# A change to a kernel

A Trainium2 kernel in Tile for eight cores. Each change is traced through the code before it is run; then its result is given, and at the end why.

## The inputs

From the reference program:

~~~python
D_MODEL = 1024
BATCH = 1
SEQ = 256
DEPTH = 2
CTX_LEN = 256
GRID_W = 64
EPS = 1e-6
CONV_W = D_MODEL // 4
CONV_K = 31
MLSTM_DH = 64
MLSTM_W = D_MODEL // 4
MLSTM_HEADS = MLSTM_W // MLSTM_DH
MLSTM_CHUNK = 64
DIFF_DH = 64
DIFF_DV = 2 * DIFF_DH
DIFF_W = D_MODEL // 2
DIFF_HEADS = DIFF_W // DIFF_DV
MIX_W = CONV_W + MLSTM_W + DIFF_W
Q_BLOCK = 128
ROPE_BASE = 10000.0
AXIS_ROT = DIFF_DH // 2
IN_SIZES = (2 * CONV_W, MLSTM_W, MLSTM_W, MLSTM_W, MLSTM_W, 4 * MLSTM_HEADS, 2 * DIFF_HEADS * DIFF_DH, 2 * DIFF_HEADS * DIFF_DH, DIFF_W)
IN_W = sum(IN_SIZES)
PEER_HEADS = 8
PEER_DK = 128
N_KEYS = 128
N_EXPERTS = N_KEYS * N_KEYS
PEER_TOPK = 16
TOKEN_BLOCK = 128
kernel_name = "hybrid_conv_mlstm_diffattn_peer_block"
_drawn_inputs = setup_float32
def setup_float32(seed: int = 0) -> dict:
    key = jax.random.key(0)
    ks = jax.random.split(key, 24)
    f32 = jnp.float32
    def nrm(k, shape, scale):
        return jax.random.normal(k, shape, f32) * scale
    gate_offset = jnp.array([0.0, 3.0, 0.0, 3.0], f32)[None, :, None]
    return {
        "x": nrm(ks[0], (BATCH, SEQ, D_MODEL), 1.0),
        "c": nrm(ks[1], (BATCH, D_MODEL), 1.0),
        "ctx": nrm(ks[2], (BATCH, CTX_LEN, D_MODEL), 1.0),
        "c_ctx": nrm(ks[3], (D_MODEL,), 1.0),
        "ada_w": nrm(ks[4], (DEPTH, D_MODEL, 6 * D_MODEL), 0.5 * D_MODEL ** -0.5),
        "ada_b": nrm(ks[5], (DEPTH, 6 * D_MODEL), 0.02),
        "norm1_g": 1.0 + nrm(ks[6], (DEPTH, D_MODEL), 0.02),
        "norm2_g": 1.0 + nrm(ks[7], (DEPTH, D_MODEL), 0.02),
        "w_in": nrm(ks[8], (DEPTH, D_MODEL, IN_W), D_MODEL ** -0.5),
        "conv_w": nrm(ks[9], (DEPTH, CONV_K, 1, CONV_W), CONV_K ** -0.5),
        "conv_b": nrm(ks[10], (DEPTH, CONV_W), 0.02),
        "conv_ln_g": 1.0 + nrm(ks[11], (DEPTH, CONV_W), 0.02),
        "conv_ln_b": nrm(ks[12], (DEPTH, CONV_W), 0.02),
        "mlstm_gate_b": gate_offset + nrm(ks[13], (DEPTH, 4, MLSTM_HEADS), 0.5),
        "mlstm_norm_g": 1.0 + nrm(ks[14], (DEPTH, MLSTM_DH), 0.02),
        "diff_lambda": nrm(ks[15], (DEPTH, 4, DIFF_DH), 0.1),
        "diff_norm_g": 1.0 + nrm(ks[16], (DEPTH, DIFF_DV), 0.02),
        "w_out": nrm(ks[17], (DEPTH, MIX_W, D_MODEL), MIX_W ** -0.5),
        "peer_wq": nrm(ks[18], (DEPTH, D_MODEL, PEER_HEADS * PEER_DK), D_MODEL ** -0.5),
        "peer_keys": nrm(ks[19], (DEPTH, PEER_HEADS, 2, N_KEYS, PEER_DK // 2), (PEER_DK // 2) ** -0.5),
        "peer_u": nrm(ks[20], (DEPTH, N_EXPERTS, D_MODEL), D_MODEL ** -0.5),
        "peer_v": nrm(ks[21], (DEPTH, N_EXPERTS, D_MODEL), PEER_HEADS ** -0.5),
        "final_g": 1.0 + nrm(ks[22], (D_MODEL,), 0.02),
    }
def setup_float32(seed=0):
    import zlib
    import numpy as np
    out = dict(_drawn_inputs(seed))
    spreads = {}
    factors = {'norm1_g': 5.138,
     'norm2_g': 4.378,
     'conv_b': 7.519,
     'conv_ln_g': 8.0,
     'conv_ln_b': 8.0,
     'mlstm_norm_g': 8.0,
     'diff_lambda': 8.0,
     'diff_norm_g': 7.298,
     'final_g': 2.828}
    for name, (base, spread) in spreads.items():
        noise = np.random.default_rng([zlib.crc32(name.encode()), seed]).standard_normal(out[name].shape)
        drawn = base * np.exp(spread * noise) if base else spread * noise
        out[name] = jnp.asarray(drawn.astype(out[name].dtype))
    for name, factor in factors.items():
        out[name] = (out[name] * factor).astype(out[name].dtype)
    return out
def setup_inputs():
    return {k: jnp.asarray(v).astype(jnp.bfloat16) for k, v in setup_float32(0).items()}
~~~

## The kernel

This version passes the check below. Parts that the changes do not touch are left out, as marked.

~~~python
import math
import numpy as np
import ml_dtypes
from concourse import mybir
import concourse.bass as bass
from concourse.kernels.custom_comms.mesh import (
    tile_mesh_allgather_device,
    tile_mesh_alltoall_device,
)
A = mybir.AluOpType
AF = mybir.ActivationFunctionType
AX = mybir.AxisListType
f32 = mybir.dt.float32
bf = mybir.dt.bfloat16
f16 = mybir.dt.float16
# ... lines 16 to 31 left out
def host_consts():
    c = {}
    fl = np.zeros((8, 128, 40), np.float32)
# ... lines 35 to 37 left out
    for r in range(8):
        h, s = r // 2, r % 2
        ff, fb = float(s == 0), float(s == 1)
        fl[r, :, 0] = ff
        fl[r, :, 1] = fb
        fl[r, :, 2] = (p // 32 == r % 4)
        fl[r, :, 3] = (p // 64 == h % 2)
        fl[r, :, 4] = -ff / 32
        fl[r, :, 5] = -fb / 32
        fl[r, :, 6 + 2 * s * 4 + h] = 1.0
        fl[r, :, 22 + (2 * s + 1) * 4 + h] = 1.0
        em[r] = (p[:, None] % 32 == p[None, :] % 32) * (p[None, :] // 32 == r % 4)
        for j in range(2):
            src = 128 * j + p[:, None]
            t = np.arange(256)[None, :]
            ok = (src <= t) if s == 0 else (src >= t)
            mk[r, :, j, :] = np.where(ok, 0.0, -1e30)
    c["fl"] = fl
# ... lines 56 to 72 left out
    for a0, na, nb in CAND:
        for a in range(a0, a0 + na):
            for b in range(nb):
# ... lines 76 to 79 left out
    pk = np.concatenate([c["fl"], rep8(c["rope"]), rep8(c["swp"]), w(rep8(c["code"])), w(c["em"]), w(c["mk"])], -1)
# ... lines 81 to 88 left out
def _kernel(tc, ins, outs):
    nc = tc.nc
    V, S, T, G = nc.vector, nc.scalar, nc.tensor, nc.gpsimd
    hc = host_consts()
    con = {k: nc.inline_tensor(v, name="cst_" + k) for k, v in hc.items()}
    ld = nc.sync.dma_start
    with tc.sbuf_pool(name="cp", bufs=1) as C, tc.sbuf_pool(name="wp", bufs=1) as W, \
# ... lines 96 to 99 left out
        def pu(dt=f32, w=512):
            return PS.tile([128, w], dt, name="pu", tag="pu", bufs=2)
        def fr(dt=f32, w=512):
            return F.tile([128, w], dt, name="fr", tag="fr")
        def fh(dt=f32, w=256):
            return F.tile([128, w], dt, name="fh", tag="fh", bufs=14)
        def sm(w, dt=f32):
            nb = w * (4 if dt in (f32, i32) else 2)
            return M.tile([128, w], dt, name="sm%d" % nb, tag="sm%d" % nb)
        def wt(shape, dt, name, tag, bufs=None):
            return W.tile(shape, dt, name=name, tag=tag, **({"bufs": bufs} if bufs else {}))
# ... lines 111 to 129 left out
        def a2a(src):
            send([src], rearrange="R P S F -> S P R F")
        modT = [None, None]
        def mod_begin(l):
            modT[l] = C.tile([128, 48, 2], f32, name="modT%d" % l)
# ... lines 135 to 137 left out
        crow = C.tile([16, 128], bf, name="crow")
        nc.scalar.dma_start(out=crow[0:8, :], in_=ins["c_ctx"][:].rearrange("(k p) -> k p", p=128))
        nc.scalar.dma_start(out=crow[8:16, :], in_=ins["c"][:, :].rearrange("o (k p) -> (o k) p", p=128))
        cwr = C.tile([32, 2, 32], bf, name="cwr")
        G.memset(cwr[:], 0.0)
        ident = C.tile([128, 128], bf, name="ident")
        nc.scalar.dma_start(out=ident[:], in_=con["id"][:, :])
        xin = M.tile([64, 1024], bf, name="xin", tag="ust", bufs=3)
        ada = {}
        gb = C.tile([128, 32], bf, name="gb")
        dl = C.tile([128, 512], bf, name="dl")
        def load_ada(l, q, gate=None):
            t = wt([128, 4, 768], bf, "ada", "GR", 2)
# ... lines 151 to 153 left out
            ld(out=t[:], in_=ins["ada_w"][l, 512 * q:512 * q + 512, :].rearrange("(k p) c -> p k c", p=128))
        load_ada(0, 0)
        ld(out=xin[0:32, :], in_=ins["ctx"][0, :, :])
        ld(out=xin[32:64, :], in_=ins["x"][0, :, :])
        load_ada(0, 1)
        pid = nc.sync.partition_id()
        rows = C.tile([98, 128], bf, name="rows")
        G.memset(rows[:], 0.0)
        zer1 = C.tile([128, 1], f32, name="zer1")
        G.memset(zer1[:], 0.0)
        eps = C.tile([128, 1], f32, name="eps")
        G.memset(eps[:], 1e-6)
        onesb = C.tile([128, 128], bf, name="onesb")
        G.memset(onesb[:], 1.0 / 128)
        one1 = C.tile([128, 1], f32, name="one1")
        G.memset(one1[:], 1.0)
        RO = {}
        pos = [0]
        def addrows(key, ap2d, eng=G):
# ... lines 173 to 178 left out
        abr = C.tile([12, 128], bf, name="abr")
        G.dma_start(out=abr[:], in_=ins["ada_b"][:, :].rearrange("l (k p) -> (l k) p", p=128))
# ... lines 181 to 186 left out
        G.dma_start(out=rows[64:66, 0:32], in_=ins["conv_b"][:, :])
        RO["cb"] = 64
        G.dma_start(out=rows[96:98, 0:64], in_=ins["mlstm_norm_g"][:, :])
        RO["mng"] = 96
        wins = [None, None]
        NWC = 560
        head = pid // 2
        def load_win(l):
            w = slot9([128, 8, NWC], bf, "win", ("W0", "B2b")[l])
            wi = ins["w_in"]
            def part(c0, start, n, reps=1, step=0):
                if reps == 1:
                    src = wi[l, :, bass.ds(start, n) if not isinstance(start, int) else slice(start, start + n)]
                    ld(out=w[:, :, c0:c0 + n], in_=src.rearrange("(k p) c -> p k c", p=128))
# ... lines 201 to 207 stand in the diff
            wins[l] = w
            def rest(gate=None):
                if gate is not None:
                    gate(w[0:1, 0, 320:321])
                part(320, head * 128 + 2576, 128)
                part(448, pid * 32, 32, 2, 256)
                part(512, pid * 32 + 1280, 32)
            return rest
        flt = C.tile([128, 40], f32, name="flt")
        fl = flt[:]
        ld(out=flt[:], in_=con["pk"][bass.ds(pid, 1), :, 0:40].rearrange("o p k -> (o p) k"))
        win_rest = load_win(0)
        wifs = [None, None]
        def make_wif(l):
            tg = fh()
            tv = tg[:, 0:256].rearrange("p (k q c) -> p k q c", q=2, c=16)
            for q in range(2):
                V.tensor_tensor(tv[:, :, q], wins[l][:, :, 544:560],
                                bc(fl[:, 6 + 16 * q:22 + 16 * q].unsqueeze(1), [128, 8, 16]), A.mult)
            ws = sm(16)
            V.tensor_reduce(ws[:].rearrange("p (k q) -> p k q", q=2), tv, AX.X, A.add)
            wif = wt([128, 8, 128], bf, "wif", "wif")
            G.tensor_copy(wif[:].rearrange("p k (q c) -> p k q c", q=2),
                          bc(ws[:].rearrange("p (k q) -> p k q", q=2).unsqueeze(3), [128, 8, 2, 64]))
            wifs[l] = wif
        pkt = C.tile([128, 1054], f32, name="pkt")
        rope = pkt[:, 40:552].rearrange("p (z t) -> p z t", z=2)
        swp = pkt[:, 552:680]
        code = pkt[:, 680:734].bitcast(i32)
        em = pkt[:, 734:798].bitcast(bf)
        mkt = pkt[:, 798:1054].bitcast(bf).rearrange("p (j t) -> p j t", j=2)
        def after(ap):
            return lambda dst: G.tensor_copy(dst, ap)
        keyr = [None, None]
        def load_keys(l, gate=None):
            keyr[l] = wt([128, 8, 2, 64], bf, "keyr", "keyr")
            if gate is not None:
                gate(keyr[l][0:1, 0, 0, 0:1])
            for p_ in range(2):
                ld(out=keyr[l][:, :, p_, :], in_=ins["peer_keys"][l, :, p_, :, :].rearrange("h n d -> n h d"))
        wo = [None, None]
        wq = {}
        def load_wo(l, gate=None):
            a = wt([128, 4, 1024], bf, "woa", "B2a")[:]
            if l == 0:
                b = slot9([128, 4, 1024], bf, "wob", "B2b")
            else:
                b = wt([128, 4, 1024], bf, "wob", "X2")[:]
# ... lines 256 to 258 left out
            for q in range(4):
                ld(out=wo[l][q // 2][:, 2 * (q % 2):2 * (q % 2) + 2, :],
                   in_=ins["w_out"][l, 256 * q:256 * q + 256, :].rearrange("(k p) c -> p k c", p=128))
        def load_wq(l, gate=None):
            for q in range(2):
                t = wt([128, 4, 1024], bf, "wq", WQ_TAG[l][q])
                if gate is not None and q == 0:
                    gate(t[0:1, 0, 0:1])
                for z in range(2):
                    r0 = 512 * q + 256 * z
                    ld(out=t[:, 2 * z:2 * z + 2, :],
# ... lines 270 to 275 left out
        def load_v(l, q, gate=None):
            t = wt([128, 16, 256], bf, "Vw", V_TAG[l][q])
            if gate is not None:
                gate(t[0:1, 0, 0:1])
            for z in range(2):
                ld(out=t[:, 8 * z:8 * z + 8, :],
# ... lines 282 to 288 left out
        def u_load(l, upto):
            while uld[l] < min(upto, 16):
                i = uld[l]
                st = M.tile([128, 1024], bf, name="ust", tag="ust", bufs=3)
                ld(out=st[:], in_=ins["peer_u"][l, 128 * i:128 * i + 128, :])
                ust[l, i] = st[:]
                uld[l] += 1
        def u_load4(l, tag, gate=None):
            i = uld[l]
            ublk.update(range(i, i + 4))
            st = wt([128, 4, 1024], bf, "ustx", tag)
            if gate is not None:
                gate(st[0:1, 0, 0:1])
            for z in range(2):
                r0 = 128 * i + 256 * z
                ld(out=st[:, 2 * z:2 * z + 2, :],
# ... lines 305 to 308 left out
        def u_fill(l, n, engs="VS"):
            for _ in range(n):
# ... lines 311 to 313 left out
                if UT[l] is None:
                    UT[l] = wt([128, 8, 2048], bf, "UT", "UT")
                u_load(l, i + 1)
                unext[l] += 1
                pt = pu(bf, 1024)
                for k in range(8):
                    T.transpose(pt[:, 128 * k:128 * k + 128], ust[l, i][:, 128 * k:128 * k + 128], ident[:])
                dst = UT[l][:, :, 128 * i:128 * i + 128]
                src = pt[:].rearrange("p (k j) -> p k j", k=8)
                if engs[i % len(engs)] == "V":
                    V.tensor_copy(dst, src)
                else:
                    S.activation(dst, src, AF.Copy)
                if i not in ublk:
                    u_load(l, uld[l] + 1)
        cp_ = pu(bf, 1024)
        T.transpose(cp_[:, 0:16], crow[:], ident[0:16, 0:16])
        cT = C.tile([128, 16], f32, name="cT")
        V.tensor_copy(cT[:], cp_[:, 0:16])
        abT = C.tile([128, 12], f32, name="abT")
        sg = C.tile([128, 16], f32, name="sg")
        S.activation(sg[:], cT[:], AF.Exp, scale=-1.0)
        V.tensor_scalar(sg[:], sg[:], 1.0, None, A.add)
        V.reciprocal(sg[:], sg[:])
        V.tensor_tensor(sg[:], sg[:], cT[:], A.mult)
        s4 = C.tile([128, 4, 8], f16, name="s4")
        sgv = sg[:].rearrange("p (v k) -> p v k", v=2)
        V.tensor_copy(s4[:, 0:2, :], sgv)
        V.tensor_tensor(s4[:, 2:4, :], sgv, s4[:, 0:2, :], A.subtract)
        xT = C.tile([128, 2, 8, 32], f32, name="xT")
        xp = pu(bf, 1024)
        for k in range(8):
            T.transpose(xp[:, 64 * k:64 * k + 64], xin[:, 128 * k:128 * k + 128], ident[0:64, 0:64])
        V.tensor_copy(xT[:].rearrange("p h k u -> p k h u"), xp[:, 0:512].rearrange("p (k h u) -> p k h u", k=8, h=2))
        ion = C.tile([128, 128], i32, name="ion")
        G.iota(ion[:], pattern=[[1, 128]], base=0, channel_multiplier=0)
        ix = C.tile([128, 128, 8], f16, name="ix")
        G.tensor_copy(ix[:], bc(ion[:].unsqueeze(2), [128, 128, 8]))
        bd = C.tile([128, 128], bf, name="bd")
        G.memset(bd[:], 0.0)
        G.memset(bd[0:64, 0:64], 1.0 / 64)
# ... lines 355 to 364 stand in the diff
        G.tensor_copy(id16[:], ident[:])
        vec = C.tile([128, 98], f32, name="vec")
        def vcol(key, l, n):
            return vec[:, RO[key] + l * n:RO[key] + (l + 1) * n]
        def rsq(out, in_, scale, n):
            t = sm(n)
            S.activation(t[:], in_, AF.Ln, scale=scale, bias=eps[:])
            S.activation(out, t[:], AF.Exp, scale=-0.5)
        def pstat(xv, nh, eng="S"):
            NT = 32 * nh
            sq = fr(bf, 1024)
# ... lines 376 to 380 left out
            pss = pu()
# ... lines 382 to 390 left out
        modc = [C.tile([128, 6, 2], f32, name="mod%d" % l) for l in range(2)]
        def mod_mm(l):
            pm = pu()
            for ct in range(6):
                for k in range(8):
                    T.matmul(pm[:, 4 * ct:4 * ct + 4], lhsT=ada[l, k // 4][:, k % 4, 128 * ct:128 * ct + 128],
                             rhs=s4[:, :, k], start=(k == 0), stop=(k == 7))
            mod = modc[l]
            pv = pm[:, 0:24].rearrange("p (c v) -> p c v", v=4)
            V.tensor_tensor(mod[:], pv[:, :, 0:2], bc(abT[:, 6 * l:6 * l + 6].unsqueeze(2), [128, 6, 2]), A.add)
            V.tensor_tensor(mod[:], pv[:, :, 2:4], mod[:], A.add)
            gather([mod[:].rearrange("p c v -> p (c v)")])
        def warm(n):
            b = pu()
            for _ in range(n):
                T.matmul(b[:].rearrange("p (a b) -> p a b", b=8), lhsT=id16[:], rhs=ix[:, 0:64, :], start=True, stop=True)
        def mchunk(l, m):
            return modT[l][:, 8 * m:8 * m + 8, :].rearrange("p k v -> p v k")
        A1 = [None, None]
        A2 = [None, None]
        def make_A(l, which=(0, 1)):
            for q, (nm, lst, m) in enumerate((("n1", A1, 1), ("n2", A2, 4))):
                if q not in which:
                    continue
                t = C.tile([128, 2, 8], f32, name="A_%s%d" % (nm, l))
                V.scalar_tensor_tensor(t[:], mchunk(l, m), 1.0, bc(vcol(nm, l, 8).unsqueeze(1), [128, 2, 8]),
# ... lines 417 to 431 stand in the diff
        V.tensor_copy(rows[64:66, 32:128].rearrange("p (g c) -> p g c", g=3), bc(rows[64:66, 0:32].unsqueeze(1), [2, 3, 32]))
        V.tensor_copy(rows[96:98, 64:128], rows[96:98, 0:64])
        vp = pu(bf, 1024)
        T.transpose(vp[:, 0:98], rows[:], ident[0:98, 0:98])
        V.tensor_copy(vec[:], vp[:, 0:98])
        warm(10)
        hTt = {}
        for hf in range(2):
            hTt[0, hf] = wt([128, 8, 2, 8, 32], f16, "hT", H_TAG[0][hf])
        begin([hTt[0, hf][:, :, a].rearrange("p r k u -> p r (k u)") for hf in range(2) for a in range(2)])
        CW = [None, None]
        cbm = C.tile([128, 2], f32, name="cbm")
        def make_conv():
            cw4 = sm(256, bf)
            pc = pu()
            for l in range(2):
                G.tensor_copy(cw4[0:32, 128 * l:128 * l + 128].rearrange("p (g c) -> p g c", g=4),
                              bc(cwr[:, l, :].unsqueeze(1), [32, 4, 32]))
                T.matmul(pc[:, 32 * l:32 * l + 32], lhsT=cw4[0:32, 128 * l:128 * l + 128], rhs=ident[0:32, 0:32],
                         start=True, stop=True)
            wsel = sm(16)
            for g in range(4):
                V.tensor_copy(wsel[32 * g:32 * g + 32, :].rearrange("p (l j) -> p l j", l=2),
                              pc[32 * g:32 * g + 32, 0:64].rearrange("p (l j g) -> p l j g", l=2, g=4)[:, :, :, g])
            for l in range(2):
                CW[l] = wt([128, 8, 128], bf, "CW", "CW%d" % l)
                V.tensor_tensor(CW[l][:], bc(em.unsqueeze(1), [128, 8, 128]),
                                bc(wsel[:, 8 * l:8 * l + 8].unsqueeze(2), [128, 8, 128]), A.mult)
        gsel = C.tile([128, 4, 16], f32, name="gsel")
        ifb = C.tile([128, 4], f32, name="ifb")
        nlam = C.tile([128, 2], f32, name="nlam")
        gd = C.tile([128, 2], f32, name="gd")
        def make_ifb():
            V.tensor_scalar(cbm[:], vec[:, RO["cb"]:RO["cb"] + 2], fl[:, 2:3], None, A.mult)
            for l in range(2):
                for q in range(2):
                    V.tensor_tensor(gsel[:, 2 * l + q, :], gb[:, 16 * l:16 * l + 16],
                                    fl[:, 6 + 16 * q:22 + 16 * q], A.mult)
            V.tensor_reduce(ifb[:], gsel[:], AX.X, A.add)
        def make_small():
            lpr = fh()
# ... lines 473 to 475 left out
            V.tensor_reduce(lsum[:], lpr[:].rearrange("p (a d) -> p a d", a=4), AX.X, A.add)
            lex = sm(4)
            S.activation(lex[:], lsum[:], AF.Exp)
            for l in range(2):
                li = 0.8 - 0.6 * math.exp(-0.3 * l)
                V.tensor_tensor(nlam[:, l:l + 1], lex[:, 2 * l + 1:2 * l + 2], lex[:, 2 * l:2 * l + 1], A.subtract)
                V.tensor_scalar(nlam[:, l:l + 1], nlam[:, l:l + 1], -li, None, A.add)
                V.tensor_scalar(gd[:, l:l + 1], vcol("dng", l, 1), 1.0 - li, None, A.mult)
        KT = [None, None]
        def make_keys(l):
            KT[l] = wt([128, 8, 128], bf, "KT", "KT")
            kp = pu(bf, 1024)
            for h in range(8):
                T.transpose(kp[:, 128 * h:128 * h + 128], keyr[l][:, h, :, :].rearrange("p a d -> p (a d)"), ident[:])
            S.activation(KT[l][:], kp[:].rearrange("p (h n) -> p h n", h=8), AF.Copy)
        def mod_hl(xnv, nh, h0, Am, shc, hi, lo):
            for h in range(nh):
                V.tensor_tensor(xnv[:, h], xnv[:, h], bc(Am[:, h0 + h].unsqueeze(2), [128, 8, 32]), A.mult)
                V.tensor_tensor(xnv[:, h], xnv[:, h], bc(shc[:, h0 + h].unsqueeze(2), [128, 8, 32]), A.add)
                S.activation(hi[:, h], xnv[:, h], AF.Copy)
                V.tensor_tensor(lo[:, h], xnv[:, h], hi[:, h], A.subtract)
        def modnorm(xv, nh, h0, Am, shc, hi, lo):
            xa = fr()
            xav = xa[:, 0:256 * nh].rearrange("p (h k u) -> p h k u", k=8, u=32)
            sq = fr(bf, 1024)
# ... lines 501 to 505 left out
            pss = pu()
# ... lines 507 to 515 left out
            for h in range(nh):
                V.tensor_tensor(xav[:, h], xav[:, h], bc(rv[:, h].unsqueeze(1), [128, 8, 32]), A.mult)
                V.tensor_tensor(xav[:, h], xav[:, h], bc(shc[:, h0 + h].unsqueeze(2), [128, 8, 32]), A.add)
                S.activation(hi[:, h], xav[:, h], AF.Copy)
            for h in range(nh):
                V.tensor_tensor(lo[:, h], xav[:, h], hi[:, h], A.subtract)
        hs0 = wt([128, 2, 2, 8, 32], f16, "hs", "GS", 2)
        make_A(0, (0,))
        mod_hl(xnv, 2, 0, A1[0], mchunk(0, 0), hs0[:, 0], hs0[:, 1])
        gather([hs0[:, a, hf].rearrange("p k u -> p (k u)") for hf in range(2) for a in range(2)])
        win_rest(after(hs0[0:1, 1, 1, 7, 31:32]))
# ... lines 527 to 535 stand in the diff
        def go(f, s, *a):
            k = f.__name__, s if isinstance(s, int) else (s.l, s.hf), str([v for v in a if isinstance(v, (int, tuple))])
            if k not in running:
                running[k] = f(s, *a)
            next(running[k], None)
        ACT_TAG = {(0, 0): "W0", (0, 1): "B2a", (1, 1): "B2b"}
        hvt, srt, h2Tt, shared = {}, {}, {}, {}
        vd = wt([128, 4, 128], f16, "dvS", "dvS")
        def half(l, hf):
            s = Half()
            s.l, s.hf, s.q = l, hf, l == 0 or hf == 1
            s.c0 = 256 * hf
            s.hT = hTt[l, hf]
            return s
        def hv_begin(s):
            if s.l not in hvt:
                hvt[s.l] = wt([128, 2, 8, 8, 32], f16, "hv", "X3")[:] if s.l == 0 else \
                    slot9([128, 2, 8, 8, 32], f16, "hv", "W0")
            s.hv = hvt[s.l][:, s.hf]
            G.tensor_copy(s.hv, s.hT[:, :, 0].rearrange("p r k u -> p k r u"))
        def snd_tile(s):
            if s.l not in srt:
                srt[s.l] = wt([128, 4, 8, 4, 32], f16, "sr", "GS", 2)
# ... lines 559 to 568 left out
        def p_if(s):
            s.w = wins[s.l]
            s.pIF = ps()[:, 0:256]
            proj(s, s.pIF, lambda k: wifs[s.l][:, k, :], [0, 1], True, True)
        def p_qk(s):
            s.pQK = ps()[:, 0:256]
            proj(s, s.pQK, lambda k: s.w[:, k, 0:128], [0, 1], True, True)
        def p_m(s):
            b = ps()
            s.pM, s.pA = b[:, 0:256], b[0:96, 256:512]
# ... lines 579 to 585 stand in the diff
            bf_ = ifb[64:128, 2 * l + 1:2 * l + 2]
            ab = fh()[0:64, :]
            S.activation(ab, s.pIF[64:128, :], AF.Abs, bias=bf_)
            S.activation(ab, ab, AF.Exp, scale=-1.0)
            S.activation(ab, ab, AF.Ln, bias=one1[0:64, :])
            yield
            s.lf = fh()[0:64, :]
            V.tensor_scalar(s.lf, s.pIF[64:128, :], bf_, 0.0, A.add, A.min)
            V.tensor_tensor(s.lf, s.lf, ab, A.subtract)
# ... lines 595 to 601 stand in the diff
                S.activation(kT[:, 0:256], s.pQK[64:128, :], AF.Copy)
            else:
                s.qk = fh()
                S.activation(s.qk[:], s.pQK, AF.Copy)
        def m_rope(s):
            s.pSw = pSw = pu()
            T.matmul(pSw[:, 0:256], lhsT=swp, rhs=s.qk[:], start=True, stop=True)
            yield
            ra, rb = fh(), fh()
            V.tensor_tensor(ra[:], s.qk[:], rope[:, 0, :], A.mult)
            V.tensor_tensor(rb[:], pSw[:, 0:256], rope[:, 1, :], A.mult)
# ... lines 613 to 621 stand in the diff
            def init(i):
                return 0.0 if hf == 0 else carry[:, i:i + 1]
            def keep(i, ap):
                if hf == 0:
                    S.activation(carry[:, i:i + 1], ap, AF.Copy)
            on = bc(one1[0:64, :], [64, 256])
            ze = bc(zer1[0:64, :], [64, 256])
            V.tensor_tensor_scan(Bf, on, lf, init(0), A.mult, A.add)
            yield
            S.mul(Bf, Bf, fl[0:64, 0:1])
            keep(0, Bf[:, 255:256])
            yield
            V.tensor_tensor_scan(Bb[:, ::-1], on, lf[:, ::-1], init(1), A.mult, A.add)
            s.scan = Bf, Bb, nf, nb, ze, init, keep
        def m_scanb(s):
            l, c0 = s.l, s.c0
            Bf, Bb, nf, nb, ze, init, keep = s.scan
            Bn = fh()[0:64, :]
            V.scalar_tensor_tensor(Bn, Bb, fl[0:64, 1:2], Bf, A.mult, A.add)
            yield
# ... lines 642 to 648 stand in the diff
            c0 = s.c0
            Bn, c_, nf, nb, ze, init, keep = s.scan
            V.tensor_tensor_scan(nf, c_, ze, init(2), A.max, A.max)
            yield
            V.tensor_tensor_scan(nb[:, ::-1], c_[:, ::-1], ze, init(3), A.max, A.max)
            keep(2, nf[:, 255:256])
            keep(3, nb[:, 0:1])
            yield
# ... lines 657 to 666 stand in the diff
            s.nk = 256 * (s.hf + 1)
            if s.hf == 0:
                b = ps()
                s.pS = [b[:, 0:256], b[:, 256:512]]
            else:
                s.pS = [ps()[:], ps()[:]]
            for i in range(2):
                T.matmul(s.pS[i][:, 0:s.nk], lhsT=s.qT[:, 128 * i:128 * i + 128], rhs=kT[:, 0:s.nk],
                         start=True, stop=True)
                if i == 0:
                    yield
        def m_soft(s):
# ... lines 679 to 685 left out
            for i in range(2):
                if i:
                    yield
                s.pr[i] = fh(f16, 512)
                S.activation(s.pr[i][:, 0:s.nk], s.pS[i][:, 0:s.nk], AF.Exp, scale=0.125, bias=s.mx[i][:, 1:2],
# ... lines 691 to 706 left out
        def m_val2(s):
            pV = s.pV
            pv = pV[:, 0:384].rearrange("p (i c) -> p i c", i=2)
            S.activation(vS[:, 2 * s.hf:2 * s.hf + 2, 0:64], pv[:, :, 0:64], AF.Copy)
            S.activation(vd[:, 2 * s.hf:2 * s.hf + 2, :], pv[:, :, 64:192], AF.Copy)
        def m_conv_in(s):
            proj(s, s.pA, lambda k: s.w[:, k, 448:544], [0], True, True)
        def m_conv_in2(s):
            sgm = fh()
            S.activation(sgm[0:32, :], s.pA[32:64, :], AF.Exp, scale=-1.0)
            S.activation(sgm[0:32, :], sgm[0:32, :], AF.Ln, bias=one1[0:32, :])
            S.activation(sgm[0:32, :], sgm[0:32, :], AF.Exp, scale=-1.0)
            yield
            u16 = fh(f16, 512)
            s.oS = wt([128, 256], f16, "oS", "oS%d" % s.hf)
            V.tensor_tensor(u16[0:32, 0:256], s.pA[0:32, :], sgm[0:32, :], A.mult)
            yield
            S.activation(s.oS[64:96, :], s.pA[64:96, :], AF.Copy)
            yield
            for g in range(4):
                dst = UB[32 * g:32 * g + 32, s.hf, 15 - g:271 - g]
                if g % 2 == 0:
                    S.activation(dst, u16[0:32, 0:256], AF.Copy)
                else:
                    V.tensor_copy(dst, u16[0:32, 0:256])
        def m_emt(s):
            pm4 = pu()
            for i in range(2):
                T.matmul(pm4[:, i:i + 1], lhsT=s.mt[32:33, 128 * i:128 * i + 128], rhs=one1[32:33, :],
# ... lines 736 to 738 left out
            S.activation(s.emt[:, 0:2], pm4[:, 0:2], AF.Exp, scale=-1.0)
        def m_weight(s, j0):
            if j0 == 0:
                s.mP = wt([128, 4 if s.hf else 2, 256], f16, "mP", "mP%d" % s.hf)
            pD, pSm = ps(), ps()
            inseg = s.hf == 0 or j0 == 2
            t = slice(s.c0, s.c0 + 256)
            for z in range(2):
                j = j0 + z
                o = pD[:, 256 * z:256 * z + 256]
# ... lines 749 to 755 stand in the diff
            yield
            V.tensor_tensor(s.mP[:, j0:j0 + 2, :].rearrange("p j t -> p (j t)"), pSm[:], dj[:], A.mult)
        def m_trans(s):
            s.PT = wt([128, 2 * (s.hf + 1), 256], f16, "PT", "PT%d" % s.hf)
            for i in range(2):
                pt = pu(f16, 1024)
                for kt in range(s.nk // 128):
                    T.transpose(pt[:, 128 * kt:128 * kt + 128], s.pr[i][:, 128 * kt:128 * kt + 128], id16[:])
                yield
                src = pt[:, 0:s.nk].rearrange("p (k q) -> p k q", q=128)
                dst = s.PT[:, :, 128 * i:128 * i + 128]
                if i % 2 == 0:
                    V.tensor_copy(dst, src)
                    yield
                else:
                    S.activation(dst, src, AF.Copy)
# ... lines 772 to 775 left out
        def m_conv(s):
# ... lines 777 to 783 left out
            pOg = pu()
            T.matmul(pOg[:, 0:256], lhsT=em[64:96, :], rhs=s.oS[64:96, :], start=True, stop=True)
            yield
            S.activation(slot(s, 2), pview(pOg[:, 0:256]), AF.Copy)
        def m_out(s):
# ... lines 789 to 805 left out
            h2m = fh(f16, 512)
# ... lines 807 to 810 left out
            S.activation(slot(s, 3), pview(pO), AF.Copy)
            s.h2v = h2v
        def m_out2(s):
            h2v = s.h2v
            ph = pu(f16, 1024)
# ... lines 816 to 818 left out
            V.tensor_scalar(slot(s, 0), pview(ph[:, 0:256]), fl[:, 3:4], None, A.mult)
            a2a(s.snd.rearrange("p s a t -> p s (a t)"))
        NT = 32
        def t_stat(s):
# ... lines 823 to 829 left out
            s.od = od = fh()
            odv = od[:, 0:4 * NT].rearrange("p (h t) -> p h t", h=4)
            rv = s.rcv.rearrange("p (h s) a t -> p h s a t", s=2)
            V.scalar_tensor_tensor(odv, rv[:, :, 1, 3, :], nlam[:, l:l + 1], rv[:, :, 0, 3, :], A.mult, A.add)
            yield
            sq = fh(bf, 512)
            V.tensor_tensor(sq[:, 2 * NT:6 * NT], od[:, 0:4 * NT], od[:, 0:4 * NT], A.mult)
            yhi = sq[:, 6 * NT:8 * NT].rearrange("p (q t) -> p q t", q=2)
            S.activation(yhi, s.yc, AF.Copy)
            S.activation(sq[:, 0:2 * NT].rearrange("p (q t) -> p q t", q=2), s.hsm, AF.Square)
            V.tensor_tensor(sq[:, 8 * NT:10 * NT].rearrange("p (q t) -> p q t", q=2), s.yc, yhi, A.subtract)
# ... lines 841 to 850 left out
            s.z = z = fh()
            zv = z[:, 0:2 * NT].rearrange("p (q t) -> p q t", q=2)
            V.tensor_tensor(zv, s.yc, bc(mu[:].unsqueeze(1), [128, 2, NT]), A.subtract)
# ... lines 854 to 859 left out
        def t_mix(s):
            l, pst, od, z = s.l, s.pst, s.od, s.z
            rs = fh()
            zv = z[:, 0:2 * NT].rearrange("p (q t) -> p q t", q=2)
            s.mix = mix = wt([128, 8, NT], f16, "mix", "mix", 2)
            ez = fh()
            S.activation(ez[:, 2 * NT:4 * NT].rearrange("p (q t) -> p q t", q=2), s.og, AF.Exp, scale=-1.0)
            S.activation(rs[:, 0:6 * NT], pst[:, 0:6 * NT], AF.Ln, bias=eps[:])
            S.activation(rs[:, 0:6 * NT], rs[:, 0:6 * NT], AF.Exp, scale=-0.5)
            S.activation(rs[:, 6 * NT:7 * NT], pst[:, 7 * NT:8 * NT], AF.Ln, scale=0.5, bias=eps[:])
            S.activation(rs[:, 6 * NT:7 * NT], rs[:, 6 * NT:7 * NT], AF.Exp, scale=-0.5)
# ... lines 871 to 874 left out
            for q in range(2):
                V.tensor_scalar(zv[:, q, :], zv[:, q, :], vcol("clg", l, 2)[:, q:q + 1], vcol("clb", l, 2)[:, q:q + 1],
                                A.mult, A.add)
            yield
            S.activation(ez[:, 0:2 * NT], z[:, 0:2 * NT], AF.Exp, scale=-1.0)
            S.activation(ez[:, 0:4 * NT], ez[:, 0:4 * NT], AF.Ln, bias=one1[:])
            S.activation(ez[:, 0:4 * NT], ez[:, 0:4 * NT], AF.Exp, scale=-1.0)
            yield
            hr = fh()
# ... lines 884 to 888 left out
        def resid(s, pd, m, n0=0, n1=8):
            l, h = s.l, s.hf
            tmp = fh()
            tv = tmp[:, 0:32 * (n1 - n0)].rearrange("p (k u) -> p k u", u=32)
            V.tensor_tensor(tv, pd, bc(mchunk(l, m)[:, h, n0:n1].unsqueeze(2), [128, n1 - n0, 32]), A.mult)
            V.tensor_tensor(xT[:, h, n0:n1], xT[:, h, n0:n1], tv, A.add)
        def t_out(s):
            l, mix = s.l, s.mix
            py = ps()
            for ks in ((4, 5, 6, 7), (2, 3), (0, 1)):
                if ks[0] != 4:
                    yield
                for d in range(8):
                    for k in ks:
# ... lines 903 to 907 left out
        def h2_begin(s):
            if s.l == 0:
                if 0 not in h2Tt:
                    h2Tt[0] = wt([128, 2, 8, 8, 32], f16, "h2T", "X3")[:]
                s.h2T = h2Tt[0][:, s.hf]
            else:
                s.h2T = slot9([128, 8, 8, 32], f16, "h2T", "W0")
            begin([s.h2T.rearrange("p r k u -> p r (k u)")])
        def h2_send(s):
            s.h2 = wt([128, 2, 1, 8, 32], f16, "h2", "h2", 2)
# ... lines 918 to 920 left out
        def gr_begin(s):
            s.GR = wt([128, 8, 16, 32], f16, "GRt", "GR", 2)
            begin([s.GR[:].rearrange("p r i u -> p r (i u)")])
        def e_begin(s):
            t = ACT_TAG[s.l, s.hf]
            s.act = wt([128, 16, 256], f16, "act", t)[:] if t == "B2a" else slot9([128, 16, 256], f16, "act", t)
            s.uh, s.gl = 0, 0
        def H(s, n, eng="S"):
            for _ in range(n):
# ... lines 930 to 938 left out
                if eng == "S":
                    S.activation(s.act[:, i, :], pH[:, 0:256], AF.Copy)
# ... lines 941 to 946 left out
        def e_q(s):
# ... lines 948 to 957 left out
            q32 = fh()
            qv = q32[:].rearrange("p (h u) -> p h u", u=32)
            S.activation(qv, pqv[:, :, 1, :], AF.Copy)
            V.tensor_tensor(qv, pqv[:, :, 0, :], qv, A.add)
            yield
            s.qh = qh = fh(f16, 512)
            S.activation(qh[:, 0:256], q32[:], AF.Copy)
            yield
            V.tensor_tensor(qh[:, 256:512], q32[:], qh[:, 0:256], A.subtract)
# ... lines 967 to 986 left out
        def e_top(s):
# ... lines 988 to 991 left out
            for z in range(2):
                en = fh()
# ... lines 994 to 1005 left out
            s.itx = itx = [fh(f16, 512) for _ in range(2)]
            itv = iti[:].rearrange("p (h a k) -> p h a k", a=2, k=16)
            for a in range(2):
                S.activation(itx[a][:].rearrange("p (j h k) -> p j h k", h=HG, k=16),
                             bc(itv[:, :, a, :].rearrange("p h j -> p j h").unsqueeze(3), [128, 16, HG, 16]), AF.Copy)
        def e_cand(s):
            stv = s.stv
            cand = fh()
            cv = cand[:, 0:HG * NCAND].rearrange("p (h c) -> p h c", c=NCAND)
            c0_ = 0
            for a0, na, nbb in CAND:
                o = cv[:, :, c0_:c0_ + na * nbb].rearrange("p h (a b) -> p h a b", b=nbb)
                V.tensor_tensor(o, bc(stv[:, :, 0, a0:a0 + na].unsqueeze(3), [128, HG, na, nbb]),
                                bc(stv[:, :, 1, 0:nbb].unsqueeze(2), [128, HG, na, nbb]), A.add)
# ... lines 1020 to 1026 left out
            s.X3 = X3 = M.tile([128, 3, HK], f16, name="X3", tag="X3", bufs=2)
            s.gx = gx = sm(HK)
            s.gxv = gxv = gx[:].rearrange("p (h k) -> p h k", k=16)
            V.tensor_tensor(gxv, bv, bc(bv[:, :, 0:1], [128, HG, 16]), A.subtract)
# ... lines 1031 to 1036 left out
            abf = sm(HG * 32, f16)
# ... lines 1038 to 1040 left out
            V.tensor_reduce(gs[:, 0:HG], gxv, AX.X, A.add)
# ... lines 1042 to 1044 left out
            for a in range(2):
                yield
                eq = fh(f16, 512)
# ... lines 1048 to 1052 left out
                while nn >= HK:
                    o = X3[:, a, :] if nn == HK else eq[:, 0:nn]
                    V.tensor_tensor(o, eq[:, 0:nn], eq[:, nn:2 * nn], A.add)
                    nn //= 2
        def e_sel(s):
            _tap("X3%d%d" % (s.l, s.hf), s.X3[:])
            pid3 = pu()
# ... lines 1060 to 1064 left out
            s.K3 = M.tile([128, 3, NT], f16, name="K3", tag="K3", bufs=2)
# ... lines 1066 to 1072 left out
        def g_chunk(s, c4):
            if c4 == 0:
                s.AB = {}
                s.GS = wt([128, 128, 32], f16, "GSt", "GS", 2)
            tb = 8 * c4
            Ae = fr(f16, 1024)
            Be = fr(f16, 1024)
# ... lines 1080 to 1088 left out
        def g_mm(s, c4):
            Av, Bv = s.AB[c4]
            for b2 in range(2):
# ... lines 1092 to 1098 left out
                S.activation(s.GS[:, :, tt:tt + 4].rearrange("p i t -> p t i"),
                             pg[:].rearrange("p (t i) -> p t i", t=4), AF.Copy)
        def g_send(s):
            a2a(s.GS[:].rearrange("p (s i) u -> p s (i u)", s=8))
        def pr_begin(q0, q1):
            PR = wt([128, 8, 2 * (q1 - q0), 32], f16, "PR", "GR", 2)
            begin([PR[:].rearrange("p r d t -> p r (d t)")])
            return PR
        def out_piece(s, qs):
            nd = 2 * len(qs)
            q0 = min(qs)
            PO = wt([128, 8, nd, 32], f16, "PO", "GS", 2)
            for q in qs:
                for d in range(2):
# ... lines 1113 to 1119 left out
                    src = pd[:, 0:256].rearrange("p (s u) -> p s u", u=32)
                    if d % 2 == 0:
                        V.tensor_copy(dst, src)
                    else:
                        S.activation(dst, src, AF.Copy)
# ... lines 1125 to 1135 left out
        def next_begin(hf):
            t = wt([128, 8, 2, 8, 32], f16, "hT", H_TAG[1][0] if hf == 0 else "X1")
            hTt[1, hf] = t
            begin([t[:, :, a].rearrange("p r k u -> p r (k u)") for a in range(2)])
        def next_h(hf):
            hs = wt([128, 2, 1, 8, 32], f16, "hs1", "h2", 2)
            yield from modnorm(xT[:, hf:hf + 1], 1, hf, A1[1], mchunk(1, 0), hs[:, 0], hs[:, 1])
            gather([hs[:, a, 0].rearrange("p k u -> p (k u)") for a in range(2)])
        id32 = C.tile([128, 128], f32, name="id32")
        def make_id32():
            G.tensor_copy(id32[:], ident[:])
        fin = {}
        def fin_part(k0, k1):
            if not fin:
                fin["pt"] = [ps(), ps()]
                fin["ss"] = pu()
                fin["n"] = 0
            sq = fh(bf, 512)
            sqv = sq[:, 0:256].rearrange("p (k t) -> p k t", k=8)[:, k0:k1]
            S.activation(sqv, xT[:, 1, k0:k1], AF.Square)
            xg = fh()
# ... lines 1157 to 1167 left out
        def fin_send():
            rs = sm(4)
            S.activation(rs[0:32, 1:2], fin["ss"][0:32, 0:1], AF.Ln, scale=0.125, bias=eps[0:32, :])
            S.activation(rs[0:32, 0:1], rs[0:32, 1:2], AF.Exp, scale=-0.5)
            om = M.tile([32, 1024], bf, name="om", tag="ust", bufs=3)
            S.activation(om[:, 0:512], fin["pt"][0][0:32, :], AF.Copy, scale=rs[0:32, 0:1])
            V.tensor_scalar(om[:, 512:1024], fin["pt"][1][0:32, :], rs[0:32, 0:1], None, A.mult)
            gather([om[:]])
            nc.sync.dma_start(out=outs[0][0, :, :].rearrange("(r u) d -> u r d", u=32), in_=oa)
        x = half(0, 1)
# ... lines 1178 to 1183 stand in the diff
        hv_begin(c)
        g_qk(c)
        go(m_scan, c)
        go(m_scan, c)
        go(m_scan, c)
        go(m_scanb, c)
        go(m_scanb, c)
        p_if(x)
# ... lines 1192 to 1197 stand in the diff
        go(m_scan2, c)
        go(g_if, x)
        go(g_if, x)
        hv_begin(x)
        u_load4(0, "X4", after(c.hT[0:1, 7, 1, 7, 31:32]))
# ... lines 1203 to 1209 stand in the diff
        go(m_soft, c)
        snd_tile(x)
        go(m_soft, c)
        go(m_rope, x)
        go(m_scan, x)
        go(m_scan, x)
        m_conv_in(c)
        go(m_softn, c)
        go(m_scan, x)
        go(m_conv_in2, c)
        p_m(x)
        go(m_scanb, x)
        go(m_scanb, x)
        go(m_conv_in2, c)
        go(m_conv_in2, c)
        go(m_trans, c)
        go(m_trans, c)
        go(m_val, c)
        go(m_soft, c)
# ... lines 1229 to 1240 stand in the diff
        m_val2(c)
        go(m_weight, c, 0)
        go(m_weight, c, 0)
        snd_tile(c)
        snd_begin(c)
        go(m_emt, c)
        go(m_conv, c)
        go(m_conv, c)
        go(m_out, c)
        go(m_conv, c)
        load_ada(1, 1)
        m_conv_in(x)
        go(m_scan2, x)
        go(m_scores, x)
        go(m_conv, c)
        go(m_trans, c)
        go(m_out, c)
        go(m_out, c)
        go(m_out, c)
        go(m_conv_in2, x)
        go(m_out, c)
        go(m_out2, c)
        go(m_out2, c)
        go(m_soft, x)
        go(m_conv_in2, x)
# ... lines 1266 to 1297 left out
        go(t_out, c)
        go(t_out, c)
        go(t_out, c)
        go(m_weight, x, 2)
        go(h2_send, c)
        go(h2_send, c)
        go(h2_send, c)
        go(m_trans, x)
        go(m_trans, x)
        go(m_conv, x)
# ... lines 1308 to 1313 stand in the diff
        go(m_soft, x)
        go(m_softn, x)
        make_keys(0)
        go(e_q, c)
        go(m_emt, x)
        go(m_emt, x)
        go(e_q, c)
        go(e_q, c)
        go(m_weight, x, 2)
        go(m_weight, x, 2)
        go(m_trans, x)
# ... lines 1325 to 1457 left out
        make_A(1)
# ... lines 1459 to 1519 left out
        c1 = half(1, 0)
# ... lines 1521 to 1543 left out
        hv_begin(c1)
# ... lines 1545 to 1548 left out
        x1 = half(1, 1)
# ... lines 1550 to 1556 left out
        p_if(c1)
# ... lines 1558 to 1560 left out
        p_m(c1)
# ... lines 1562 to 1564 left out
        go(m_val, c1)
        p_qk(c1)
        go(m_val, c1)
        go(g_if, c1)
        go(g_if, c1)
        g_qk(c1)
        p_if(x1)
        go(m_scan, c1)
        hv_begin(x1)
        go(m_scan, c1)
        go(m_scan, c1)
# ... lines 1576 to 1587 stand in the diff
        go(m_scan, x1)
        go(m_val, x1)
        go(m_scan, x1)
        u_load4(1, "X5")
        go(m_scanb, x1)
        go(m_scanb, x1)
# ... lines 1594 to 1602 stand in the diff
        u_fill(1, 1, "V")
        u_fill(1, 1, "S")
        m_conv_in(x1)
        go(m_scan2, c1)
        go(m_conv_in2, x1)
        go(m_conv_in2, x1)
        go(m_conv_in2, x1)
        go(m_scores, x1)
        go(m_scores, x1)
        go(m_val, x1)
# ... lines 1613 to 1770 left out
        oa = wt([32, 8, 2048], bf, "oa", "UT")[:, :, 0:1024]
# ... lines 1772 to 1777 left out
~~~

## The check

Each version is built for the chip and then run in the instruction-level simulator with its race detector on. The run must end, and the outputs must be finite and agree with the reference within bounds. A version can fail by a data race, a semaphore race, a deadlock, NaN or inf, wrong values, a read of memory that it has not written, or a refusal by the build. The simulator fills memory that was never written with NaN and refuses most reads of bytes that still belong to an earlier tile. Tile gives a tile its slot at its first write; tiles of one tag take their slots in the order in which the code first writes them, while other ready work may be reordered; a deadlock over slots is found when the kernel is built. The race detector takes semaphore waits and drains, with what follows from them, as order. Queue order serves between TensorE's matmuls and transposes, except in the row-tile case below; on another engine it does not order a compute instruction's write after an earlier compute instruction's read, whatever the distance. It also counts as data races, when nothing orders them, two engines on one PSUM bank and 32-partition quadrant, reads included; two matmuls from different row tiles of one tiling mode into one bank and quadrant; and two Pool instructions in which different Q7 cores both read or both write the same 16 partitions, the cores being counted from each operand's start partition. A wait on an engine's compute instruction covers its earlier compute instructions. Most reads of SBUF or PSUM bytes last written under another tensor's name are refused, padding included.

## Change 1, to the kernel above

~~~diff
--- before.py
+++ after.py
@@ -201,7 +201,8 @@
                 else:
                     src = wi[l, :, bass.ds(start, reps * step)].rearrange("(k p) (z c) -> p k z c", p=128, z=reps)
                     for z in range(reps):
-                        ld(out=w[:, :, c0 + n * z:c0 + n * z + n], in_=src[:, :, z, 0:n])
+                        y = (1, 0, 2)[z] if reps == 3 else z
+                        ld(out=w[:, :, c0 + n * y:c0 + n * y + n], in_=src[:, :, z, 0:n])
             part(544, 1536, 16)
             part(0, pid * 64 + 1552, 64, 2, 512)
             part(128, head * 64 + 512, 64, 3, 256)
@@ -355,10 +356,10 @@
         G.memset(bd[64:128, 64:128], 1.0 / 64)
         UB = C.tile([128, 2, 284], f16, name="UB")
         G.memset(UB[:], 0.0)
-        w1 = C.tile([64, 512], f32, name="w1")
-        G.memset(w1[32:64, :], 1.0)
-        w2 = C.tile([64, 512], f32, name="w2")
-        G.memset(w2[0:32, :], 1.0 / 32)
+        w1 = C.tile([128, 512], f16, name="w1")
+        G.memset(w1[:], 1.0)
+        w2 = C.tile([128, 512], f16, name="w2")
+        G.memset(w2[:], 1.0)
         vS = C.tile([128, 4, 65], f16, name="vS")
         G.memset(vS[:], 1.0)
         id16 = C.tile([128, 128], f16, name="id16")
@@ -417,15 +418,15 @@
                                        A.add, A.mult)
                 lst[l] = t
         rs0 = pstat(xT[:], 2, "V")
+        ap_ = pu(bf, 1024)
+        T.transpose(ap_[:, 0:12], abr[:], ident[0:12, 0:12])
+        V.tensor_copy(abT[:], ap_[:, 0:12])
+        mod_mm(0)
         make_wif(0)
         xn = fr()
         xnv = xn[:].rearrange("p (h k u) -> p h k u", k=8, u=32)
         for h in range(2):
             V.tensor_tensor(xnv[:, h], xT[:, h], rep_k(rs0, 2)[h], A.mult)
-        ap_ = pu(bf, 1024)
-        T.transpose(ap_[:, 0:12], abr[:], ident[0:12, 0:12])
-        V.tensor_copy(abT[:], ap_[:, 0:12])
-        mod_mm(0)
         gate = after(modc[0][0:1, 0, 0:1])
         gate(pkt[0:1, 0:1])
         ld(out=pkt[:], in_=con["pk"][bass.ds(pid, 1), :, :].rearrange("o p k -> (o p) k"))
@@ -527,9 +528,6 @@
         ld(out=dl[:], in_=ins["diff_lambda"][:, :, :].rearrange("l g h -> (l g h)").partition_broadcast(128))
         u_load(0, 3)
         _tap("hs0", hs0[:])
-        make_A(0, (1,))
-        make_ifb()
-        make_conv()
         class Half:
             pass
         running = {}
@@ -579,7 +577,7 @@
             proj(s, s.pM, lambda k: s.w[:, k, 128:256], [0, 1], True, True)
         kk = wt([128, 512], f32, "kk", "kk")
         kT = kk[0:64, :]
-        mkT = kk[64:128, :]
+        ks = wt([128, 512], f16, "ks", "ks")
         carry = C.tile([64, 4], f32, name="carry")
         def g_if(s):
             l, c0, hf = s.l, s.c0, s.hf
@@ -595,7 +593,7 @@
         def g_qk(s):
             if s.q:
                 qq = fh()
-                s.qT, s.mqT = qq[0:64, :], qq[64:128, :]
+                s.qT = qq[0:64, :]
             if s.hf == 0:
                 if s.q:
                     S.activation(s.qT, s.pQK[0:64, :], AF.Copy)
@@ -613,9 +611,18 @@
             V.tensor_tensor(s.qT, ra[0:64, :], rb[0:64, :], A.add)
             V.tensor_tensor(kT[:, 256:512], ra[64:128, :], rb[64:128, :], A.add)
         def m_copy(s):
+            t = slice(s.c0, s.c0 + 256)
+            S.activation(ks[0:64, t], s.pM[0:64, :], AF.Copy, scale=0.125)
             if s.q:
-                S.activation(s.mqT, s.pM[0:64, :], AF.Copy)
-            S.activation(mkT[:, s.c0:s.c0 + 256], s.pM[64:128, :], AF.Copy, scale=0.125)
+                q2 = fh(f16, 512)
+                s.q2, s.ql = q2[:, 0:256], q2[0:64, 256:512]
+                S.activation(s.q2[64:128, :], s.pM[64:128, :], AF.Copy)
+            yield
+            V.scalar_tensor_tensor(ks[64:128, t], s.pM[0:64, :], 0.125, ks[0:64, t], A.mult, A.subtract)
+            if s.q:
+                yield
+                V.tensor_tensor(s.ql, s.pM[64:128, :], s.q2[64:128, :], A.subtract)
+                S.activation(s.q2[0:64, :], s.pM[64:128, :], AF.Copy)
         def m_scan(s):
             l, c0, hf, lf = s.l, s.c0, s.hf, s.lf
             Bf, Bb, nf, nb = [fh()[0:64, :] for _ in range(4)]
@@ -642,7 +649,9 @@
             c_ = fh()[0:64, :]
             V.scalar_tensor_tensor(c_, s.pIF[0:64, :], ifb[0:64, 2 * l:2 * l + 1], Bn, A.add, A.subtract)
             yield
-            S.activation(w1[0:32, c0:c0 + 256], c_[0:32, :], AF.Copy)
+            S.activation(w1[0:32, c0:c0 + 256], c_[0:32, :], AF.Copy, scale=1.0 / 32)
+            yield
+            V.scalar_tensor_tensor(w1[64:96, c0:c0 + 256], c_[0:32, :], 1.0 / 32, w1[0:32, c0:c0 + 256], A.mult, A.subtract)
             keep(1, Bb[:, 0:1])
             s.scan = Bn, c_, nf, nb, ze, init, keep
         def m_scan2(s):
@@ -657,10 +666,15 @@
             if s.q:
                 nfs = fh()
                 S.mul(nfs[32:64, :], nf[32:64, :], fl[32:64, 4:5])
-                V.scalar_tensor_tensor(w2[32:64, c0:c0 + 256], nb[32:64, :], fl[32:64, 5:6], nfs[32:64, :], A.mult, A.add)
+                t = slice(c0, c0 + 256)
+                wm = fh()
+                V.scalar_tensor_tensor(wm[32:64, :], nb[32:64, :], fl[32:64, 5:6], nfs[32:64, :], A.mult, A.add)
                 yield
+                S.activation(w2[32:64, t], wm[32:64, :], AF.Copy)
                 s.mt = fh()
-                V.scalar_tensor_tensor(s.mt[32:64, :], w2[32:64, c0:c0 + 256], -32.0, Bn[32:64, :], A.mult, A.add)
+                V.scalar_tensor_tensor(s.mt[32:64, :], wm[32:64, :], -32.0, Bn[32:64, :], A.mult, A.add)
+                yield
+                V.tensor_tensor(w2[96:128, t], wm[32:64, :], w2[32:64, t], A.subtract)
         def m_scores(s):
             s.mx, s.pr, s.pS = {}, {}, {}
             s.mxt = M.tile([128, 8], f32, name="mxt", tag="mxt%d" % s.hf, bufs=1)
@@ -749,7 +763,9 @@
                 T.matmul(o, lhsT=w1[:, 128 * j:128 * j + 128], rhs=w2[:, t], start=True, stop=not inseg)
                 if inseg:
                     T.matmul(o, lhsT=ident[:], rhs=mkt[:, z, :], start=False, stop=True)
-                T.matmul(pSm[:, 256 * z:256 * z + 256], lhsT=mkT[:, 128 * j:128 * j + 128], rhs=s.mqT, start=True, stop=True)
+                o = pSm[:, 256 * z:256 * z + 256]
+                T.matmul(o, lhsT=ks[:, 128 * j:128 * j + 128], rhs=s.q2, start=True, stop=False)
+                T.matmul(o, lhsT=ks[0:64, 128 * j:128 * j + 128], rhs=s.ql, start=False, stop=True)
             yield
             dj = fr()
             S.activation(dj[:], pD[:], AF.Exp)
@@ -1178,6 +1194,9 @@
         c = half(0, 0)
         load_wo(0)
         p_if(c)
+        make_A(0, (1,))
+        make_ifb()
+        make_conv()
         p_qk(c)
         go(g_if, c)
         go(g_if, c)
@@ -1192,6 +1211,7 @@
         p_qk(x)
         make_small()
         go(m_scanb, c)
+        go(m_scanb, c)
         go(m_scan2, c)
         go(m_scan2, c)
         p_m(c)
@@ -1203,7 +1223,9 @@
         go(m_scores, c)
         go(m_scores, c)
         g_qk(x)
-        m_copy(c)
+        go(m_copy, c)
+        go(m_copy, c)
+        go(m_copy, c)
         u_load4(0, "X5")
         u_fill(0, 1, "S")
         go(m_soft, c)
@@ -1229,12 +1251,16 @@
         go(m_softn, c)
         go(m_val, c)
         go(m_scanb, x)
+        go(m_scanb, x)
         go(m_scan2, x)
         go(m_trans, c)
         go(m_rope, x)
         go(m_weight, c, 0)
-        m_copy(x)
+        go(m_copy, x)
+        go(m_copy, x)
+        go(m_copy, x)
         go(m_conv_in2, c)
+        go(m_scan2, c)
         go(m_scan2, c)
         go(m_emt, c)
         go(m_scan2, x)
@@ -1308,6 +1334,7 @@
         h2_begin(c)
         go(h2_send, c)
         go(m_conv, x)
+        go(m_scan2, x)
         go(m_scan2, x)
         mod_begin(1)
         mod_mm(1)
@@ -1576,12 +1603,14 @@
         go(m_scanb, c1)
         go(m_scanb, c1)
         go(m_scanb, c1)
+        go(m_scanb, c1)
         go(m_scan2, c1)
         go(m_scan2, c1)
         go(g_if, x1)
         p_qk(x1)
         g_qk(x1)
-        m_copy(c1)
+        go(m_copy, c1)
+        go(m_copy, c1)
         go(g_if, x1)
         go(m_scan, x1)
         m_val2(c1)
@@ -1594,9 +1623,13 @@
         go(m_rope, x1)
         go(m_rope, x1)
         go(m_scanb, x1)
+        go(m_scanb, x1)
         go(m_scan2, x1)
         p_m(x1)
-        m_copy(x1)
+        go(m_copy, x1)
+        go(m_copy, x1)
+        go(m_copy, x1)
+        go(m_scan2, x1)
         go(m_scan2, x1)
         go(m_scan2, x1)
         go(m_scan2, x1)
~~~

### Trace

1. The hunks, in order.
- `part`: for `reps == 3` only, blocks 0 and 1 of `w` swap columns, so 128:192 holds k, 192:256 holds q and 256:320 keeps v.
- `w1`, `w2` become [128,512] f16, all ones.
- `ap_`/`abT`/`mod_mm(0)` move ahead of `make_wif(0)`; `make_A(0,(1,))`, `make_ifb`, `make_conv` move to just after `p_if(c)`.
- `mkT` goes, `ks` (f16, tag "ks") arrives; `mqT` goes from `qq`.
- `m_copy` becomes a generator with `s.q2`, `s.ql` in one "fh" tile.
- `m_scanb` gains a yield and a write of `w1[64:96]`.
- `m_scan2` gains `wm`, a later write of `w2[32:64]`, a yield and a write of `w2[96:128]`.
- `m_weight` gains a second `pSm` matmul.
- The schedule gains `go` calls.

2. Column swap. `part(128, head * 64 + 512, 64, 3, 256)` is the only three-rep call printed. z=0 lands at 192, z=1 at 128, z=2 at 256. `p_m` projects columns 128:256, so `pM[0:64]` is k and `pM[64:128]` is q. `m_copy` scales `pM[0:64]` by 0.125 into `ks` and takes q from `pM[64:128]`. Consistent.

3. Algebra of the split. `ks` rows 0:64 are hi(k), rows 64:128 are k minus hi. `q2` holds hi(q) in both halves; `ql` is q minus hi at rows 0:64. The first matmul gives (hi k + lo k)·hi q, the second hi k·lo q, with flags start/stop True/False then False/True over the same columns. z=1 issues its start while z=0's group is already finished, so clearing that bank's bits costs nothing. This closes.

4. Operand legality. `V.scalar_tensor_tensor(ks[64:128, t], pM[0:64], 0.125, ks[0:64, t]...)` has one PSUM and one SBUF input. The two-SBUF-input additions pair `c_[0:32]` with `w1[0:32]`, and `wm[32:64]` with `w2[32:64]`: same quadrant each, which is what the Trainium skill's VectorE page asks. All f16 writes go to SBUF. Space: `w1` and `w2` fall from 2 KiB to 1 KiB per partition each and `ks` adds 1 KiB, so there is no net growth.

5. Moved blocks. `make_ifb` writes `ifb` and `cbm` before `go(g_if, c)` reads `ifb`. `make_conv` fills `CW` before any `m_conv`. `mod_mm(0)` still follows the `abT` copy. `p_if` uses `wifs`, made earlier. No read moves ahead of its writer here.

6. Segment counts. `go` runs one segment per call.
- `m_copy`: two yields with `s.q`, three segments. c, x and x1 get three calls. c1 has `s.q` False (l=1, hf=0), one yield, two segments, two calls.
- `m_scanb`: three yields, four segments. c gets 2+2, x gets 2+2, c1 gets 4 in the hunk, x1 gets 2+2.
- `m_scan2` with `s.q`: four yields, five segments. c: two calls in the hunk after `m_scanb`, one after `p_m(c)`, two in the hunk near `go(m_emt, c)`: five. x: two calls around that `m_emt`, one after `m_conv_in(x)`, two after `go(m_conv, x)`: five.
All generators finish. The remaining question is whether each finishes in time.

7. When does `w2` receive its data for c? New segments of `m_scan2`:
 - seg 1: `nf`;
 - seg 2: `nb` and the keeps;
 - seg 3: `nfs` and `wm`, then yield;
 - seg 4: `S.activation(w2[32:64, t], wm[32:64, :], AF.Copy)`, `s.mt`, yield;
 - seg 5: `V.tensor_tensor(w2[96:128, t], wm[32:64, :], w2[32:64, t], A.subtract)`.
In the old version seg 3 itself wrote `w2[32:64]`; seg 4 wrote only `s.mt`.

8. When does `m_weight(c, 0)` read it? Its first yield stands after the z loop, so its first call traces `T.matmul(o, lhsT=w1[...], rhs=w2[:, t], ...)` for z=0 and z=1. The schedule in the hunk reads:
 `go(m_trans, c)`, `go(m_rope, x)`, `go(m_weight, c, 0)`, three `go(m_copy, x)`, `go(m_conv_in2, c)`, `+go(m_scan2, c)`, `go(m_scan2, c)`, `go(m_emt, c)`.
Every schedule line between the third `m_scan2(c)` call and this point is printed or in the diff, and none calls `m_scan2` for c. Only segments 1 to 3 precede the matmul. Both writes of `w2[:, 0:256]` come after it in trace order.

9. Could dependency tracking repair that? Tile derives edges from access history, so the later writes become write-after-read against the matmul. The matmul keeps its earlier place and reads the memset contents: `G.memset(w2[:], 1.0)`. No race and no unwritten memory, but rows 32:64 and 96:128 are all 1.0 where -m/32 parts belong.

10. Numbers. Rows 0:32 and 64:96 give c (32 × c/32, hi plus lo). Rows 32:64 contribute 32 × 1 × 1 = 32, and rows 96:128 another 32. So D = c + 64 on unmasked entries instead of c minus the stabiliser. `c_` is the input gate plus bias minus `Bn`; `Bn` sums log-forget values and is at most 0, so `c_` is at least the gate and grows along the scan. With `norm1_g` scaled by 5.138 the gate pre-activations spread by about 5, and log-forget sums over 256 tokens reach roughly minus two hundred. `S.activation(dj[:], pD[:], AF.Exp)` therefore exceeds fp32 range (exp above about 88) for many entries. Even at D = 64 exp is about 6e27, and the product with `pSm` goes into `s.mP`, an f16 tile whose largest finite value is 65504. Inf appears in `mP`; summing infinities of both signs in the value matmul yields NaN. Masked entries have exp(-1e30) = 0 and do not remove the others.

11. Same pattern for x. `go(m_weight, x, 2)` is printed before the hunk with `go(m_conv, x)` and the last two `go(m_scan2, x)`. Three `m_scan2(x)` calls are printed earlier; lines 1266 to 1297 are left out, but the old version's fourth call sits in that late hunk. On the printed calls only seg 3 has run, so columns 256:512 of `w2` are also still ones.

12. "fh" pressure. `wm` and `q2` add live tiles. A count around the second `m_scanb(x)` gives c: Bn, wm, q2, one pr, sgm; x: qk, Bn, c_. That is about 8 of 14 slots, so no slot cycle is shown.

13. Weighing. The column swap, the hi/lo algebra, legality and generator totals close. The fault that holds on every schedule is step 8: `m_weight` runs before the segments that now write `w2`. A later data race is not implied, since edges exist for the order as traced. Overflow is met first, in `dj` or `mP`, and carries on as NaN. The forecast is NaN or inf, with finite wrong values as the lesser alternative.

Verdict before the run: it produces NaN or inf (chance of passing: 3 in 100).

### Result

The version produced NaN or inf.

~~~text
concourse.bass_interp.WorkerFailure: Worker process crashed during simulation: 1 (exit code 1), 2 (exit code 1), 3 (exit code 1), 4 (exit code 1), 5 (exit code 1), 6 (exit code 1), 7 (exit code 1), 8 (exit code 1)
Worker 1 raised bass_rust.NonfiniteError: dt.float32@ps_651_set:[[512, 128], [1, 512]]_acted has 23886 nonfinite elements, 36.4471435546875%
(The other workers' errors are in this exception's `raised`, and on stderr.)
~~~

## Trying a fix

Step 8 found it. `ps_651` is a 128 by 512 fp32 PSUM tile, as `pD` is, and 23886 of its 65536 activated values are nonfinite, which fits `AF.Exp` into `dj`. The repair must trace both `w2` writes in the third segment, for c and x.

~~~diff
--- before.py
+++ after.py
@@ -670,10 +670,9 @@
                 wm = fh()
                 V.scalar_tensor_tensor(wm[32:64, :], nb[32:64, :], fl[32:64, 5:6], nfs[32:64, :], A.mult, A.add)
+                S.activation(w2[32:64, t], wm[32:64, :], AF.Copy)
+                V.tensor_tensor(w2[96:128, t], wm[32:64, :], w2[32:64, t], A.subtract)
                 yield
-                S.activation(w2[32:64, t], wm[32:64, :], AF.Copy)
                 s.mt = fh()
                 V.scalar_tensor_tensor(s.mt[32:64, :], wm[32:64, :], -32.0, Bn[32:64, :], A.mult, A.add)
-                yield
-                V.tensor_tensor(w2[96:128, t], wm[32:64, :], w2[32:64, t], A.subtract)
         def m_scores(s):
             s.mx, s.pr, s.pS = {}, {}, {}
~~~

The third `m_scan2` call precedes each printed `m_weight`, so both parts of -m/32 are in `w2` when `pD` is formed. `s.mt` stays in the fourth segment, before `m_emt`, and the spare fifth call does nothing. No "fh" tile is added, their order is unchanged and `wm` ends a segment earlier, so slot pressure does not grow. The main risk is a fault later in the run that the first hid, perhaps at a left-out line. Chance of passing: 80 in 100.

The patched version passed the check.

The run confirms that the overflow is gone once both `w2` writes stand in segment three; the patched version was not run on a chip. It cures the fault for c and x, adding no wait beyond the data's own. It gives up the yields that spread the copy and subtraction, and leaves a fifth `go(m_scan2, ...)` idle. "The repair must trace both `w2` writes in the third segment" is too strong: enough calls before the reader would also serve.

## Why change 1 failed

The rule comes from the code and from Tile's dependency tracking: a matmul reads what the traced order has written, and later writes only wait for it. Before the change, segment three of `m_scan2` wrote `w2[32:64, ...]` itself, so the three calls ahead of each printed `m_weight` were enough.

On a chip (not run) the same order would feed the same ones to the matmul and the weights would be wrong, so harm would follow.

The trace in hindsight. The forecast was right. Steps 7 and 8 decided it, and their segment and call counts hold when recounted. Step 10's gate spread and "roughly minus two hundred" are guesses; the nonfinite count supports the overflow. It surfaced already at an activation result, likely `dj`, before `mP`. Step 11 leaned on left-out lines; its fault in x is real on the printed calls, and the patched version does not have it. Step 12's slot tally was a guess; the failing version was built and began to run, so no slot deadlock was found.

To carry over. When a generator stage gains a yield and its write of a shared operand slides to a later segment, count the `go` calls made before each reader, not only the total. A buffer preset by a memset gives the early reader finite wrong inputs, not an unwritten-memory error.
